# A change to a kernel

A Trainium2 kernel in Tile. Each change is traced through the code before it is run; then its result is given, and at the end why.

## The inputs

From the reference program:

~~~python
D_MODEL = 1024
BATCH = 1
SEQ = 256
DEPTH = 2
N_MEM = 256
D_MIX = D_MODEL
CONV_HEADS = 4
CONV_DIM = D_MIX // 4
CONV_WIDTH = 3
REC_HEADS = 4
REC_DIM = D_MIX // 2
REC_HEAD_DIM = REC_DIM // REC_HEADS
REC_EXPAND = 128
REC_FDIM = REC_HEADS * REC_EXPAND
CHUNK = 64
POOL_DIM = D_MIX - CONV_DIM - REC_DIM
POOL_WINDOWS = (2, 4, 8, 16)
POOL_GROUP = POOL_DIM // len(POOL_WINDOWS)
D_IN = 3 * CONV_DIM + 2 * REC_FDIM + 2 * REC_DIM + POOL_DIM
CA_HEADS = 4
CA_HEAD_DIM = D_MODEL // CA_HEADS
D_FF = 2816
ALPHA = (2.0 * DEPTH) ** 0.25
BETA = (8.0 * DEPTH) ** -0.25
LN_EPS = 1e-5
RMS_EPS = 1e-6
kernel_name = 'hymba_style_conv_hgrn2_pool_hybrid'
_drawn_inputs = setup_inputs
def setup_inputs(seed: int = 0) -> dict:
    key = jax.random.key(seed)
    ks = jax.random.split(key, 24)
    f32 = jnp.float32
    nrm = lambda k, shp, sc: jax.random.normal(k, shp, f32) * sc
    return {
        'x': nrm(ks[0], (BATCH, SEQ, D_MODEL), 1.0),
        'mem': nrm(ks[1], (BATCH, N_MEM, D_MODEL), 1.0),
        'ffn1_gate': nrm(ks[2], (DEPTH, D_MODEL, D_FF), BETA * D_MODEL ** -0.5),
        'ffn1_up': nrm(ks[3], (DEPTH, D_MODEL, D_FF), BETA * D_MODEL ** -0.5),
        'ffn1_down': nrm(ks[4], (DEPTH, D_FF, D_MODEL), BETA * D_FF ** -0.5),
        'w_in': nrm(ks[5], (DEPTH, D_MODEL, D_IN), D_MODEL ** -0.5),
        'conv_w': nrm(ks[6], (DEPTH, CONV_WIDTH, CONV_DIM), CONV_WIDTH ** -0.5),
        'rec_lb': nrm(ks[7], (DEPTH, REC_FDIM), 0.5),
        'rec_norm_g': 1.0 + nrm(ks[8], (DEPTH, REC_DIM), 0.02),
        'pool_w': nrm(ks[9], (DEPTH, len(POOL_WINDOWS), POOL_GROUP, POOL_GROUP), POOL_GROUP ** -0.5),
        'pool_scale': 1.0 + nrm(ks[10], (DEPTH, POOL_DIM), 0.02),
        'w_out': nrm(ks[11], (DEPTH, D_MIX, D_MODEL), BETA * D_MIX ** -0.5),
        'ca_q': nrm(ks[12], (DEPTH, D_MODEL, D_MODEL), D_MODEL ** -0.5),
        'ca_k': nrm(ks[13], (DEPTH, D_MODEL, D_MODEL), D_MODEL ** -0.5),
        'ca_v': nrm(ks[14], (DEPTH, D_MODEL, D_MODEL), BETA * D_MODEL ** -0.5),
        'ca_o': nrm(ks[15], (DEPTH, D_MODEL, D_MODEL), BETA * D_MODEL ** -0.5),
        'ffn2_gate': nrm(ks[16], (DEPTH, D_MODEL, D_FF), BETA * D_MODEL ** -0.5),
        'ffn2_up': nrm(ks[17], (DEPTH, D_MODEL, D_FF), BETA * D_MODEL ** -0.5),
        'ffn2_down': nrm(ks[18], (DEPTH, D_FF, D_MODEL), BETA * D_FF ** -0.5),
        'ln_g': 1.0 + nrm(ks[19], (DEPTH, 4, D_MODEL), 0.02),
        'ln_b': nrm(ks[20], (DEPTH, 4, D_MODEL), 0.02),
    }
def setup_inputs(seed=0):
    import zlib
    import numpy as np
    out = dict(_drawn_inputs(seed))
    spreads = {}
    factors = {'rec_norm_g': 8.0, 'pool_scale': 8.0}
    for name, (base, spread) in spreads.items():
        noise = np.random.default_rng([zlib.crc32(name.encode()), seed]).standard_normal(out[name].shape)
        drawn = base * np.exp(spread * noise) if base else spread * noise
        out[name] = __import__('jax').numpy.asarray(drawn.astype(out[name].dtype))
    for name, factor in factors.items():
        out[name] = (out[name] * factor).astype(out[name].dtype)
    return out
~~~

## The kernel

This version passes the check below. Parts that the changes do not touch are left out, as marked.

~~~python
from contextlib import ExitStack, nullcontext
import concourse.bass as bass
import concourse.tile as tile
from concourse import mybir
from concourse._compat import with_exitstack
from concourse.masks import make_identity
F32 = mybir.dt.float32
F32R = mybir.dt.float32r
U8 = mybir.dt.uint8
AF = mybir.ActivationFunctionType
ALU = mybir.AluOpType
AX = mybir.AxisListType
E = mybir.EngineType
PSUM = bass.MemoryType.PSUM
P = 128
DEPTH = 2
SEQ = 256
DM = 1024
DFF = 2816
NT = SEQ // P
NK = DM // P
HEADS = 4
ALPHA = (2.0 * DEPTH) ** 0.25
LN_EPS = 1e-5
RMS_EPS = 1e-6
CHUNK = 512
LEVELS = (1, 2, 4, 8, 16, 32, 64)
WINDOWS = (2, 4, 8, 16)
PAD = 16
class Halves:
    def __init__(self):
        self.tiles = [None, None]
    def __getitem__(self, at):
        k = at[1]
        if isinstance(k, slice):
            n = k.start // 4
            return self.tiles[n][(at[0], slice(k.start - 4 * n, k.stop - 4 * n), *at[2:])]
        return self.tiles[k // 4][(at[0], k % 4, *at[2:])]
class Weights:
    def __init__(self, hi, lo, per, todo):
        self.hi, self.lo, self.per, self.todo = hi, lo, per, todo
    def at(self, k, cols):
        j, kk = divmod(k, self.per)
        return self.hi[j][:, kk, cols], self.lo[j][:, kk, cols]
@with_exitstack
def model(ctx: ExitStack, tc: tile.TileContext, t: dict, out: bass.AP):
    nc = tc.nc
    cst = ctx.enter_context(tc.tile_pool(name="cst", bufs=1))
    wp = ctx.enter_context(tc.tile_pool(name="wp", bufs=1))
    sm = ctx.enter_context(tc.tile_pool(name="sm", bufs=2))
    ps = ctx.enter_context(tc.tile_pool(name="ps", bufs=4, space=PSUM))
    def acc(shape=(P, 2, SEQ), tag="acc"):
        return ps.tile(list(shape), F32, tag=tag, name=tag)
    loads, normed, lows = [], [], []
    def split(hi, lo, src):
        nc.scalar.copy(hi, src)
        lows.append(nc.vector.tensor_tensor(lo, src, hi.bitcast(F32), op=ALU.subtract))
    def load(src, k0, nk, c0, ncol, fine=False, dealt=False, across=False):
        hi, lo, todo = [], [], []
        step = 2048 // ncol
        for a in range(k0, k0 + nk, step):
            half = step // 2
            raw = [
                wp.tile([P, 1024], F32, tag="raw", name="raw", bufs=6).rearrange("p (k c) -> p k c", c=ncol)
                for _ in range(2)
            ]
            part = 1 if fine else half
            for b in range(0, step, part):
                to = raw[b // half][:, b % half : b % half + part, :]
                if dealt:
                    c, u = divmod(a // 2, 2)
                    at = slice(c * CHUNK + 2 * P * b, c * CHUNK + 2 * P * (b + 1))
                    rows = src[at, c0 : c0 + ncol].rearrange("(p u) c -> p u c", u=2)[:, u, :]
                    loads.append(nc.sync.dma_start(to[:, 0, :], rows))
                elif across:
                    rows = src[:, c0 : c0 + ncol].rearrange("(p k) c -> p k c", p=P)
                    loads.append(nc.sync.dma_start(to, rows[:, a + b : a + b + part, :]))
                else:
                    loads.append(nc.sync.dma_start(
                        to, src[(a + b) * P : (a + b + part) * P, c0 : c0 + ncol].rearrange("(k p) c -> p k c", p=P)
                    ))
            for s in range(2):
                h = wp.tile([P, 1024], F32R, tag="whi", name="whi", bufs=8)
                w = wp.tile([P, 1024], F32R, tag="wlo", name="wlo", bufs=8)
                h = h.rearrange("p (k c) -> p k c", c=ncol)
                w = w.rearrange("p (k c) -> p k c", c=ncol)
                r = raw[s]
                if fine:
                    todo += [(h[:, b, :], w[:, b, :], r[:, b, :]) for b in range(half)]
                else:
                    split(h, w, r)
                hi.append(h)
                lo.append(w)
        return Weights(hi, lo, half, todo)
    def halves(a):
        return a.rearrange(
            "p (h c) -> p h c" if len(a.shape) == 2 else "p r (h c) -> p r h c", h=2
        )
    def product(o, w, x, start, stop, more=False):
        x = x.rearrange("p (h c) -> p c h" if len(x.shape) == 2 else "p r (h c) -> p r c h", h=2)
        o = o.rearrange("p (c h) -> p c h" if len(o.shape) == 2 else "p r (c h) -> p r c h", h=2)
        nc.tensor.matmul(o, w, x, start=start, stop=stop, skip_group_check=more)
    def sums(o):
        return o.rearrange("p (c h) -> p h c" if len(o.shape) == 2 else "p r (c h) -> p r h c", h=2)
    def mm_cols(w, cols, x):
        o = acc()
        for k in range(NK - 1):
            product(o, w.at(k, cols)[0], x[:, k], k == 0, False)
        for k in range(NK):
            product(o[:, 0, :], w.at(k, cols)[1], x[:, k, 0, :], False, False)
        product(o, w.at(NK - 1, cols)[0], x[:, NK - 1], False, True)
        return sums(o)
    def add(dst, o):
        dst = dst if len(dst.shape) == 3 else halves(dst)
        nc.scalar.copy(dst, o[:, 1])
        nc.vector.tensor_tensor(dst, o[:, 0], dst, op=ALU.add)
    def mm_rows(o, xh, xl, wh, wl, start, stop, more=False):
        product(o, xh, wh, start, False, more)
        product(o, xh, wl, False, False, more)
        product(o, xl, wh, False, stop, more)
    def tok(i):
        return slice(i * P, (i + 1) * P)
    prm = cst.tile([P, 32], F32, name="prm")
    invc = cst.tile([P, 2, PAD], F32, name="invc")
    lbs = cst.tile([P, DEPTH, HEADS], F32, name="lbs")
    oml = cst.tile([P, DEPTH, HEADS], F32, name="oml")
    nhalf = cst.tile([P, 16], F32, name="nhalf")[:, 0:HEADS]
    h = [cst.tile([P, DM], F32, name=f"h{i}") for i in range(NT)]
# ... lines 129 to 131 left out
    idn = cst.tile([P, P], F32, name="idn")
    make_identity(nc, idn)
    pdn = cst.tile([P, P], F32, name="pdn")
    nc.gpsimd.tensor_copy(pdn.rearrange("p (r b) -> p b r", b=4), idn.rearrange("p (b r) -> p b r", b=4))
    jdn = cst.tile([P, P], F32, name="jdn")
    nc.gpsimd.memset(jdn, 0.0)
    nc.gpsimd.affine_select(
        out=jdn, in_=jdn, compare_op=ALU.not_equal, fill=1.0, base=1 - P, pattern=[[1, P]], channel_multiplier=1
    )
    xT = cst.tile([P, NK, 2, SEQ], F32R, name="xT")
    mT = Halves()
    xTh, xTl = xT[:, :, 0, :], xT[:, :, 1, :]
    early_rows, early_memory = (cst.tile([P, 2048], F32, tag=f"mT{n}", name=f"early{n}") for n in range(2))
    kTh = cst.tile([P, NK, SEQ], F32R, name="kTh")
    kTl = cst.tile([P, NK, SEQ], F32R, name="kTl")
    def transposed_half(src, i, j, dh, dl, unit=idn, keep=None):
        pt = acc((P, 4, P))
        for k in range(4):
            nc.tensor.transpose(pt[:, k, :], src[:, (4 * j + k) * P : (4 * j + k + 1) * P], unit)
        split(dh[:, 4 * j : 4 * j + 4, tok(i)], dl[:, 4 * j : 4 * j + 4, tok(i)], pt)
        if keep:
            nc.scalar.copy(keep[j], pt)
    def transposed(src, i, dh, dl, unit=idn, keep=None):
        for j in range(2):
            transposed_half(src, i, j, dh, dl, unit, keep)
    def load_memory(mp, behind):
        m = early_memory.rearrange("p (b j k) -> p k b j", b=8, k=NK)
        with tc.issue_after(behind.ins):
            for a in range(4):
                nc.gpsimd.dma_start(
                    early_memory[a * 32 : a * 32 + 32].rearrange("p (b f) -> p b f", b=8),
                    t["mem"][0, :, a * 256 : (a + 1) * 256].rearrange("(b i) f -> i b f", i=32),
                )
        def later():
            for n in range(2):
                turned = mp.tile([P, NT, CHUNK], F32, tag="up", name="turned", bufs=1)
                for k in range(2):
                    nc.vector.transpose(
                        turned[:, k, :].rearrange("p (k b j) -> p k b j", k=2, j=32),
                        m[:, 4 * n + 2 * k : 4 * n + 2 * k + 2],
                    )
                mT.tiles[n] = cst.tile([P, 4, 2, SEQ], F32R, tag=f"mT{n}", name=f"mT{n}")
                for k in range(2):
                    d = slice(4 * n + 2 * k, 4 * n + 2 * k + 2)
                    split(mT[:, d, 0, :], mT[:, d, 1, :], turned[:, k, :].rearrange("p (k t) -> p k t", k=2))
        return later
    wpool = cst.tile([P, DEPTH, 2, P], F32, name="wpool")
    consts = cst.tile([P, 256], F32, name="consts")
    idc = consts[:, 0:32]
    masks = consts[:, 32:72].bitcast(U8).rearrange("p (b n c) -> p b n c", b=NT, c=16)
    nc.gpsimd.memset(nhalf, -0.5)
    cw = prm[:, 0:12].rearrange("p (l k j) -> p l k j", l=DEPTH, j=2)
    ng = prm[:, 20:28].rearrange("p (l h) -> p l h", l=DEPTH)
    psc = prm[:, 28:32].rearrange("p (l j) -> p l j", l=DEPTH)
    def small_parameters(op):
        spare = early_rows[:, 0:DM]
        rows = spare[:, 0:P]
        nc.gpsimd.memset(rows, 0.0)
        nc.gpsimd.dma_start(rows[0:12, :], t["conv_w"].rearrange("l k (j p) -> (l k j) p", p=P))
        nc.gpsimd.dma_start(rows[12:20, :], t["rec_lb"].rearrange("l (h p) -> (l h) p", p=P))
        nc.gpsimd.dma_start(rows[20:28, :], t["rec_norm_g"].rearrange("l (h p) -> (l h) p", p=P))
        nc.gpsimd.dma_start(rows[28:32, :], t["pool_scale"].rearrange("l (j p) -> (l j) p", p=P))
        nc.gpsimd.memset(wpool, 0.0)
        for g in range(2):
            q = slice(g * 64, g * 64 + 64)
            nc.gpsimd.dma_start(
                wpool[q, :, :, q].rearrange("r l j c -> r (l j) c"),
                t["pool_w"].rearrange("l (j g) r c -> g r (l j) c", g=2)[g],
            )
        narrow = [c for c in LEVELS if c < 32]
        mf = spare[:, P : P + NT * len(narrow) * 64].rearrange("p (b n c) -> p b n c", b=NT, c=64)
        nc.gpsimd.memset(mf, 1.0)
        for b in range(NT):
            for n, c in enumerate(narrow):
                m = mf[:, b, n, :].rearrange("p (a c) -> p a c", c=c)
# ... lines 207 to 218 left out
        cnt = op.tile([P, 2, PAD], F32, name="cnt", bufs=1)
        wcol = op.tile([P, 2], F32, name="wcol", bufs=1)
# ... lines 221 to 226 left out
        def later():
            pt = acc((P, P))
            nc.tensor.transpose(pt, rows, idn)
            nc.vector.tensor_copy(prm, pt[:, 0:32])
            for j in range(2):
                nc.vector.tensor_scalar_min(cnt[:, j, :], cnt[:, j, :], wcol[:, j : j + 1])
            nc.vector.reciprocal(invc, cnt)
            lb = [prm[:, 12:16], prm[:, 16:20]]
            mx = op.tile([P, HEADS], F32, name="mx", bufs=1)
            nc.vector.tensor_tensor(mx, lb[0], lb[1], op=ALU.max)
            e = op.tile([P, DEPTH, HEADS], F32, name="e", bufs=1)
            s = op.tile([P, HEADS], F32, name="s", bufs=1)
            for l in range(DEPTH):
                nc.vector.tensor_tensor(e[:, l, :], lb[l], mx, op=ALU.subtract)
            nc.scalar.activation(e, e, AF.Exp)
            nc.vector.tensor_tensor(s, e[:, 0, :], e[:, 1, :], op=ALU.add)
            nc.vector.reciprocal(s, s)
            for l in range(DEPTH):
                nc.vector.tensor_tensor(e[:, l, :], e[:, l, :], s, op=ALU.mult)
            nc.vector.tensor_tensor(lbs[:, 0, :], e[:, 0, :], e[:, 0, :], op=ALU.subtract)
            nc.vector.tensor_tensor(s, e[:, 0, :], e[:, 1, :], op=ALU.add)
            nc.vector.tensor_tensor(lbs[:, 1, :], s, e[:, 0, :], op=ALU.subtract)
            nc.vector.tensor_scalar(oml, lbs, -1.0, 1.0, op0=ALU.mult, op1=ALU.add)
        return later, made
    def ln_params(l, n):
        g = wp.tile([P, DM], F32, tag="lng", name="lng")
        b = wp.tile([P, DM], F32, tag="lnb", name="lnb")
        nc.sync.dma_start(g, t["ln_g"][l, n : n + 1, :].to_broadcast([P, DM]))
        nc.sync.dma_start(b, t["ln_b"][l, n : n + 1, :].to_broadcast([P, DM]))
        return g, b
    squares = kTh[:, 4:8, :].rearrange("p k c -> p (k c)")
    def finish(mm, y, scale, gb, units, last=False, junk=None):
        g, b = gb
        for i in range(NT):
            st = sm.tile([P, 4, 6], F32, tag="st", name="st")
            pieces, size = [slice(0, 512), slice(512, DM)], 512
            if last and i == NT - 1:
                pieces, size = [slice(0, 512), slice(512, 768), slice(768, DM)], 256
                c = slice(512, DM)
                v = halves(h[i][:, c])
                nc.vector.scalar_tensor_tensor(v, v, ALPHA / scale, sums(y[i][1]), op0=ALU.mult, op1=ALU.add)
            for c in pieces:
                n = c.start // 512
                v = halves(h[i][:, c])
                if len(pieces) == 3 and n:
                    o = acc((P, 256))
                    mm(i, n, slice(c.start - 512, c.stop - 512), o, None)
                    nc.vector.tensor_tensor(v, v, sums(o), op=ALU.add)
                else:
                    mm(
                        i, n, slice(0, 512), None,
                        None if last or not i or not n else lambda: transposed(h[0], 0, xTh, xTl, units[0]),
                    )
                    nc.vector.scalar_tensor_tensor(
                        v, v, ALPHA / scale, sums(y[i][n]), op0=ALU.mult, op1=ALU.add,
                        accum_out=None if junk is None else st[:, n, 0:1],
                    )
                for d in range(c.start, c.stop, size):
                    if junk is None:
                        nc.vector.bn_stats(st[:, d // size, :], h[i][:, d : d + size])
            mv = sm.tile([P, 2], F32, tag="mv", name="mv")
            rs = sm.tile([P, 1], F32, tag="rs", name="rs")
            if junk is not None:
                nc.vector.tensor_scalar(
                    mv[:, 0:1], st[:, 0, 0:1], st[:, 1, 0:1], -1.0 / DM, op0=ALU.add, op1=ALU.mult
                )
                nc.scalar.activation(junk, h[i], AF.Square, bias=mv[:, 0:1], accum_out=mv[:, 1:2])
                nc.vector.tensor_scalar(rs, mv[:, 1:2], 1.0 / DM, LN_EPS / scale / scale, op0=ALU.mult, op1=ALU.add)
            else:
                nc.vector.bn_aggr(mv, st[:, 0 : DM // size, :])
                nc.vector.tensor_scalar_add(rs, mv[:, 1:2], LN_EPS / scale / scale)
            nc.gpsimd.tensor_tensor(rs, rs, nhalf[:, 0:1], op=ALU.pow)
            cs = [slice(0, 512), slice(512, DM)]
            for c in cs:
                nc.vector.scalar_tensor_tensor(
                    h[i][:, c], h[i][:, c], mv[:, 0:1], g[:, c],
                    op0=ALU.subtract if junk is None else ALU.add, op1=ALU.mult,
                )
            for c in pieces:
                normed.append(nc.vector.scalar_tensor_tensor(
                    h[i][:, c], h[i][:, c], rs, b[:, c], op0=ALU.mult, op1=ALU.add
                ))
                if last:
# ... lines 310 to 312 left out
    def project_back(slabs, late, gb, scale, unit, between=lambda: None):
# ... lines 314 to 316 left out
        def mm(u, i, k, n):
            if u not in made:
                made[u] = slabs[u]()
            w, xh, xl = made[u]
            wh, wl = w.at(k, slice(n * 512, n * 512 + 512))
            mm_rows(
                y[i][n], xh[:, k, tok(i)], xl[:, k, tok(i)], wh, wl,
                u == 0 and k == 0, u == total - 1 and k == 1,
            )
        for u in range(total - late):
# ... lines 327 to 331 left out
        def tail(i, n, cols, alone, between):
            for u in range(total - late, total):
                if between is not None and u == total - late + 1:
                    between()
                for k in range(2):
                    mm(u, i, k, n)
        return finish(tail, y, scale, gb, (unit, unit), junk=squares if unit is pdn else None)
    def ffn(l, name, n, pend=None, last=False, early=None):
        gate, up, down = (t[f"{name}_{x}"][l] for x in ("gate", "up", "down"))
        with tc.tile_pool(name="ffn", bufs=2, reuse_waits="tile") as fp:
            acts = []
            def act_tiles():
                ah = fp.tile([P, 4, SEQ], F32R, tag="ah", name="ah", bufs=3)
                al = fp.tile([P, 4, SEQ], F32R, tag="al", name="al", bufs=3)
                return ah, al
            def products(o, w, i, k):
                wh, wl = w.at(k, slice(0, CHUNK))
                mm_rows(o, xTh[:, k, tok(i)], xTl[:, k, tok(i)], wh, wl, k == 0, k == NK - 1)
            def all_products(w):
                o = [acc((P, CHUNK)) for _ in range(NT)]
                for a in range(0, NK, 2):
                    for i in range(NT):
                        for k in range(a, a + 2):
                            products(o[i], w, i, k)
                return o
            def activations():
                return fp.tile([P, NT, CHUNK], F32, tag="sg", name="sg", bufs=1)
            def ordered(v):
                return v.rearrange("p (a k j) -> p a k j", a=4, j=32)
            def in_order(o):
                return o.rearrange("p (a j k) -> p a k j", a=4, j=32)
            def activate(s, i, og):
                nc.scalar.activation(ordered(s[:, i, :]), in_order(og), AF.Silu)
            def gated(s, i, ou):
                v = ordered(s[:, i, :])
                nc.vector.tensor_tensor(v, in_order(ou), v, op=ALU.mult)
            def turn(s):
                ah, al = act_tiles()
                x = fp.tile([P, 4, NT, P], F32, tag="dealt", name="dealt", bufs=1)
                for a in range(4):
                    nc.sync.dma_start(x[a * 32 : a * 32 + 32], s[:, :, a * P : (a + 1) * P])
                d = fp.tile([P, NT, 4, P], F32, tag="up", name="square", bufs=1)
                for i in range(NT):
                    nc.vector.transpose(
                        d[:, i].rearrange("p k (b r) -> p b k r", b=4),
                        x[:, :, i, :].rearrange("p b (k j) -> p b k j", k=4),
                    )
                d = d.rearrange("p i k t -> p k i t")
                split(*(y.rearrange("p k (i t) -> p k i t", i=NT) for y in (ah, al)), d)
                return ah, al
            def first():
                s = activations()
                wg = load(gate, 0, NK, 0, CHUNK, fine=pend is None)
                wu = load(up, 0, NK, 0, CHUNK) if pend is not None else None
                if pend is None:
                    idle = kTh[:, 0:2, :].rearrange("p k c -> p (k c)")
                    nc.vector.memset(idle.bitcast(F32), 0.0)
                    def busy(n):
                        for _ in range(n):
                            nc.tensor.matmul(blank, idle[:, 0:P], idle, start=True, stop=True)
                    with tc.manual_schedule(engines={E.Activation, E.DVE, E.PE}):
                        blank = acc((P, 512), "dn")
                        og = [acc((P, CHUNK), "dn") for _ in range(NT)]
                        def group(k, *tiles):
                            wh, wl = wg.at(k, slice(0, CHUNK))
                            for i in tiles:
                                xh, xl = xTh[:, k, tok(i)], xTl[:, k, tok(i)]
                                product(og[i], xh, wh, k == 0, False)
                                product(og[i], xl, wh, False, False)
                                product(og[i], xh, wl, False, k == NK - 1)
                        def turn_x(i, j):
                            pt = acc((P, 4, P))
                            for k in range(4):
                                nc.tensor.transpose(pt[:, k, :], h[i][:, (4 * j + k) * P : (4 * j + k + 1) * P], pdn)
                            whole.append((q[(2, 3, 0, 1)[2 * i + j]], pt))
                            return lambda: split(
                                *(x[:, 4 * j : 4 * j + 4, tok(i)] for x in (xTh, xTl)), pt
                            )
# ... lines 410 to 412 left out
                        busy(1)
                        parts.append(turn_x(0, 1))
                        busy(1)
                        parts.append(turn_x(1, 0))
                        parts.append(turn_x(1, 1))
                        parts[0]()
                        split(*wg.todo[0])
                        split(*wg.todo[1])
                        parts[2]()
                        split(*wg.todo[2])
                        parts[1]()
                        split(*wg.todo[3])
                        parts[3]()
                        group(0, 0)
# ... lines 427 to 429 left out
                        for k in range(2, NK):
                            if k + 2 < NK:
                                split(*wg.todo[k + 2])
                            if k < 6:
                                nc.scalar.copy(*whole[k - 2])
                            group(k, 0, 1)
                    wu = load(up, 0, NK, 0, CHUNK)
                    bx.extend(blocks_of_x())
                    ou = all_products(wu)
# ... lines 439 to 441 left out
                else:
                    for i in range(NT):
# ... lines 444 to 448 left out
                        for k in range(NK):
                            if i == 0 and k == NK // 2:
                                pend(q[0:2])
                            products(ou, wu, i, k)
                        gated(s, i, ou)
                return turn(s)
            def hidden(c0, between=lambda: None):
                s = activations()
                o = all_products(load(gate, 0, NK, c0, CHUNK))
                for i in range(NT):
                    activate(s, i, o[i])
                between()
                o = all_products(load(up, 0, NK, c0, CHUNK))
                for i in range(NT):
                    gated(s, i, o[i])
                return turn(s)
            def blocks_of_x():
                for n, i, j in ((2, 0, 0), (3, 0, 1)) if early is None else ():
                    part = (slice(None), slice(4 * j, 4 * j + 4), tok(i))
                    nc.vector.tensor_tensor(q[n], xTh[part].bitcast(F32), xTl[part].bitcast(F32), op=ALU.add)
                parts = [
                    tuple(y[:, 2 * n : 2 * n + 2, :].rearrange("p k (h t) -> p (k h) t", t=P) for y in (kTh, kTl))
                    for n in range(4)
                ]
                for n, o, a, b, op in (
                    (0, 1, 0, 1, ALU.subtract), (2, 0, 2, 0, ALU.subtract), (1, 2, 1, 2, ALU.subtract), (3, 3, 3, 2, ALU.add)
                ):
                    nc.vector.tensor_tensor(q[o], q[a], q[b], op=op)
                    split(*parts[n], q[o])
                return parts
            def by_seven(c0, bx, between):
                def rows_by_columns(r):
                    return r.rearrange("p (k c) -> p k c", c=CHUNK)
                def pieces(*tags):
                    return [
                        rows_by_columns(
                            (fp if "spare" in g else wp).tile([P, DM], F32, tag=g, name="raw", bufs=6 if g == "raw" else 1)
                        )
                        for g in tags
                    ]
                def block(m, j, to):
                    for i in range(2):
                        k = 4 * j + 2 * i
                        loads.append(nc.sync.dma_start(
                            to[i], m[k * P : (k + 2) * P, c0 : c0 + CHUNK].rearrange("(k p) c -> p k c", p=P)
                        ))
                    return to
                homes = [("spare0", "spare1"), ("lng", "lnb"), ("raw", "raw")]
                n = sevens.index(c0 // CHUNK)
                w00 = block(gate, 0, pieces(*homes[n % 3]))
                w01 = block(up, 0, pieces(*homes[(n + 1) % 3]))
                w10 = block(gate, 1, pieces("spare2", "raw"))
                def parts_of(r, plus=None):
                    hi, lo = [], []
                    for i in range(2):
                        if plus is not None:
                            nc.vector.tensor_tensor(r[i], r[i], plus[i], op=ALU.add)
                        h = wp.tile([P, 1024], F32R, tag="whi", name="whi", bufs=8)
                        w = wp.tile([P, 1024], F32R, tag="wlo", name="wlo", bufs=8)
                        h, w = (rows_by_columns(x) for x in (h, w))
                        split(h, w, r[i])
                        hi.append(h)
                        lo.append(w)
                    return Weights(hi, lo, 2, [])
                def part_of_x(i, j):
                    d = slice(4 * j, 4 * j + 4)
                    return xTh[:, d, tok(i)], xTl[:, d, tok(i)]
                def run(o, x, w, more=False):
                    for k in range(4):
                        wh, wl = w.at(k, slice(0, CHUNK))
                        mm_rows(o, x[0][:, k, :], x[1][:, k, :], wh, wl, k == 0 and not more, k == 3, more)
                def put(o, a, op, b):
                    nc.vector.tensor_tensor(ordered(o), in_order(a), ordered(b), op=op)
                s = activations()
                ef = fp.tile([P, NT, CHUNK], F32, tag="up", name="halves", bufs=1)
                e, f = ef[:, 0, :], ef[:, 1, :]
                def taken(o, bank):
                    nc.scalar.copy(ordered(o), in_order(bank))
                def more(to, m, j):
                    for i in range(2):
                        k = 4 * j + 2 * i
                        nc.gpsimd.dma_start(
                            to[i], m[k * P : (k + 2) * P, c0 : c0 + CHUNK].rearrange("(k p) c -> p k c", p=P),
                            accum_op=ALU.add,
                        )
                o = [acc((P, CHUNK)) for _ in range(3)]
                run(o[0], part_of_x(0, 0), parts_of(w00))
                taken(s[:, 0, :], o[0])
                run(o[1], bx[0], parts_of(w00, w01))
                more(w01, up, 1)
                run(o[2], part_of_x(0, 1), parts_of(w10))
                between[0]()
                put(s[:, 0, :], o[2], ALU.add, s[:, 0, :])
                w11 = block(up, 1, pieces(*homes[(n + 2) % 3]))
                run(o[0], bx[1], parts_of(w00, w11), True)
                more(w00, gate, 1)
                taken(e, o[0])
                between[1]()
                nc.scalar.activation(s[:, 0, :], s[:, 0, :], AF.Silu)
                put(e, o[1], ALU.subtract, e)
                run(o[0], bx[2], parts_of(w01), True)
                taken(f, o[0])
                o.append(acc((P, CHUNK)))
                run(o[3], bx[3], parts_of(w11))
                put(f, o[1], ALU.subtract, f)
                run(o[0], part_of_x(1, 1), parts_of(w00), True)
                def left():
                    activate(s, 1, o[0])
                    put(e, o[3], ALU.add, e)
                    nc.vector.tensor_tensor(s, s, ef, op=ALU.mult)
                    return turn(s)
                return left
            def last_hidden(c0):
                ah, al = act_tiles()
                s = activations()[:, 0, :].rearrange("p (j c) -> p j c", j=2)
                r = fp.tile([P, NT, CHUNK], F32, tag="up", name="up", bufs=1)[:, 0, :].rearrange("p (j c) -> p j c", j=2)
                for m, o in ((gate, s), (up, r)):
                    w = load(m, 0, NK, c0, 2 * P)
                    for j in range(2):
                        add(o[:, j, :], mm_cols(w, slice(j * P, (j + 1) * P), xT))
                    if m is gate:
                        nc.scalar.activation(s, s, AF.Silu)
                nc.vector.tensor_tensor(s, r, s, op=ALU.mult)
                for j in range(2):
                    split(
                        *(x[:, j, :].rearrange("p (i b r) -> p i b r", i=2, b=4) for x in (ah, al)),
                        s[:, j, :].rearrange("p (i r b) -> p i b r", i=2, b=4),
                    )
                return ah, al
            def slab(c, u):
                w = load(down, c * 4 + 2 * u, 2, 0, DM, dealt=c < len(chunks) - 1)
                ah, al = acts[c]
                return w, ah[:, 2 * u : 2 * u + 2, :], al[:, 2 * u : 2 * u + 2, :]
            sevens = (2, 4)
            bx = []
            if early is None:
                d = [fp.tile([P, DM], F32, tag=f"spare{n}", name="quarters", bufs=1) for n in range(2)]
            else:
                d = [wp.tile([P, DM], F32, tag=g, name="quarters") for g in ("lng", "lnb")]
            q = [d[n // 2].rearrange("p (n k t) -> p n k t", n=2, t=P)[:, n % 2] for n in range(4)]
            chunks = [(c, min(CHUNK, DFF - c)) for c in range(0, DFF, CHUNK)]
            def rows_of(a, i, k, m, first, final, cols=slice(0, 512), alone=None):
                w, ah, al = a
                wh, wl = w.at(k, slice(m * 512 + cols.start, m * 512 + cols.stop))
                o = ys[i][m] if alone is None else alone
                mm_rows(o, ah[:, k, tok(i)], al[:, k, tok(i)], wh, wl, first, final)
            def both(c, u):
                a = slab(c, u)
                for i in range(NT):
                    for k in range(2):
                        for m in range(2):
                            apart = last and i == m == k == u == 1 and c == 3
                            rows_of(a, i, k, m, c == u == k == 0, apart)
            todo = [(c, u) for c in range(4) for u in range(2)]
            later = (0, 0, 0, 2, 0, 2) if early is None else (0, 1, 0, 1, 0, 2)
            for c, (c0, ncol) in enumerate(chunks):
                if not c:
                    acts.append(first())
                    ys = [[acc((P, 512), "dn") for _ in range(2)] for _ in range(NT)]
                elif c in sevens:
                    left = by_seven(c0, bx, [lambda: both(*todo.pop(0)), lambda: both(*todo.pop(0))])
                else:
                    acts.append(hidden(c0) if ncol == CHUNK else last_hidden(c0))
                if c == 1 and early is None:
                    bx.extend(blocks_of_x())
                if c == max(sevens) + 1:
                    gb = ln_params(l, n)
                if c == 1 and early is not None:
                    with tc.issue_after(loads[-1].ins):
                        rest = early(fp)
                if c == 3 and early is not None:
                    with tc.issue_after(lows[-1].ins):
                        rest[0]()
                    nc.gpsimd.tensor_copy(early_memory[:, 0:2048:256], acts[2][0][:, 0, 0:8].bitcast(F32))
                    turn_memory = load_memory(fp, loads[-1])
                if c == 5 and early is not None:
                    with tc.issue_after(lows[-1].ins):
                        turn_memory()
                if c in sevens:
                    acts.append(left())
                else:
                    for _ in range(later[c]):
                        both(*todo.pop(0))
            end = [slab(4, 0), slab(4, 1), slab(5, 0)]
            def tail(i, m, cols, alone, between):
                for u, a in enumerate(end):
                    if between is not None and u == 1:
                        between()
                    for k in range(2):
                        first = alone is not None and u == 0 and k == 0
                        rows_of(a, i, k, m, first, u == 2 and k == 1, cols, alone)
            return finish(tail, ys, 0.5, gb, (idn, jdn) if name == "ffn1" else (pdn, pdn), last, None if last else squares)
    def keys(l, c, between={}):
        w = load(t["ca_k"][l], 0, NK, c * CHUNK, CHUNK, across=True)
        for p in range(2):
            o = sm.tile([P, 2, SEQ], F32, tag="sums", name="sums", bufs=1)
            for j in range(2):
                between.get(4 * p + 2 * j, lambda: None)()
                add(o[:, j, :], mm_cols(w, slice((2 * p + j) * P, (2 * p + j + 1) * P), mT))
            d = slice(4 * c + 2 * p, 4 * c + 2 * p + 2)
            split(kTh[:, d, :], kTl[:, d, :], o)
    def values(l, c, vh, vl, between={}):
        w = load(t["ca_v"][l], 0, NK, c * CHUNK, CHUNK, across=True)
        for i in range(NT):
            o = acc((P, 512))
            for k in range(NK):
                if k % 2 == 0:
                    between.get(4 * i + k // 2, lambda: None)()
                wh, wl = w.at(k, slice(0, CHUNK))
                mm_rows(o, mT[:, k, 0, tok(i)], mT[:, k, 1, tok(i)], wh, wl, k == 0, k == NK - 1)
            d = slice(c * CHUNK, (c + 1) * CHUNK)
            split(halves(vh[:, i, d]), halves(vl[:, i, d]), sums(o))
    def mixer(l, fill):
        w_in = t["w_in"][l]
        with tc.tile_pool(name="mix", bufs=1, reuse_waits="tile") as mp:
            def columns(c0, ncol, take, behind=lambda p: None, after=None):
                with tc.issue_after(after) if after is not None else nullcontext():
                    w = load(w_in, 0, NK, c0, ncol)
                for j in range(ncol // P):
                    take(j, mm_cols(w, slice(j * P, (j + 1) * P), xT))
                    if j % 2:
                        behind(j // 2)
                    yield
            f = mp.tile([P, NT, HEADS, P], F32, tag="f", name="f")
            q = mp.tile([P, NT, HEADS, P], F32, tag="q", name="q")
            k = mp.tile([P, NT, HEADS, P], F32, name="k")
            v = mp.tile([P, NT, 512], F32, name="v")
            AT = mp.tile([P, NT, HEADS, P], F32, name="AT")
            nc.gpsimd.memset(AT, 0.0)
            square = mp.tile([P, NT, HEADS, 32], F32, name="square")
            def ev_f(p):
                c = slice(2 * p, 2 * p + 2)
                nc.scalar.activation(f[:, :, c, :], f[:, :, c, :], AF.Sigmoid)
                for hh in (2 * p, 2 * p + 1):
                    nc.vector.tensor_scalar(
                        f[:, :, hh, :], f[:, :, hh, :], oml[:, l, hh : hh + 1], lbs[:, l, hh : hh + 1],
                        op0=ALU.mult, op1=ALU.add,
                    )
                nc.vector.tensor_scalar(
                    k[:, :, 2 * p : 2 * p + 2, :], f[:, :, 2 * p : 2 * p + 2, :], -1.0, 1.0,
                    op0=ALU.mult, op1=ALU.add,
                )
            for _ in columns(1280, 512, lambda j, o: add(f[:, :, j, :], o), ev_f, normed[-1].ins):
                pass
            for _ in columns(768, 512, lambda j, o: add(q[:, :, j, :], o)):
                pass
            gb = ln_params(l, 1)
            def values_by_halves():
                w = load(w_in, 0, NK, 1792, 512)
                for i in range(NT):
                    o = acc((P, 512))
                    for kk in range(NK):
                        wh, wl = w.at(kk, slice(0, 512))
                        mm_rows(o, xTh[:, kk, tok(i)], xTl[:, kk, tok(i)], wh, wl, kk == 0, kk == NK - 1)
                        if kk == NK // 2 - 1:
                            yield
                    nc.scalar.copy(halves(v[:, i, :]), sums(o))
                    yield
            def add_forward(dst, o):
                r = mp.tile([P, NT, P], F32, tag="half", name="half")
                nc.scalar.copy(r, o[:, 1])
                nc.vector.tensor_tensor(dst[:, 0:P], o[:, 0, 0], r[:, 0], op=ALU.add)
                nc.vector.tensor_tensor(dst[:, P:], o[:, 0, 1, ::-1], r[:, 1, ::-1], op=ALU.add)
            pu = mp.tile([P, 2, PAD + SEQ], F32, name="pu")
            nc.gpsimd.memset(pu[:, :, 0:PAD], 0.0)
            def window(n, name):
                return mp.tile([P, 2, PAD + SEQ], F32, tag=f"pw{n}", name=name)
            def in_window(n, name):
                return window(n, name).rearrange("p a t -> p (a t)")[:, 0:512]
            cv = [mp.tile([P, 2, SEQ], F32, name=f"cv{j}") for j in range(2)]
            u = mp.tile([P, 2, 2 + SEQ], F32, name="u")
            nc.gpsimd.memset(u[:, :, 0:2], 0.0)
            def ev_g(p):
                nc.scalar.activation(sg[:, 2 * p : 2 * p + 2, :], sg[:, 2 * p : 2 * p + 2, :], AF.Sigmoid)
                for hh in (2 * p, 2 * p + 1):
                    nc.vector.tensor_scalar_mul(sg[:, hh, :], sg[:, hh, :], ng[:, l, hh : hh + 1])
            def between():
                yield from values_by_halves()
                yield from columns(2816, 256, lambda j, o: add_forward(pu[:, j, PAD:], o))
                yield from columns(0, 512, lambda j, o: add_forward(cv[j // 2][:, j % 2, :], o))
                yield from columns(512, 256, lambda j, o: add_forward(u[:, j, 2:], o))
            fill_in = between()
            def products_of_others(n):
                for _ in range(n):
                    next(fill_in)
# ... lines 734 to 736 left out
            def view(x, base, *dims, keep=False):
                return bass.AP(
                    tensor=x.tensor, offset=x.offset + base,
                    ap=[list(x.ap[0])] + [list(d) for d in dims if keep or d[1] > 1],
                )
            other = HEADS * P
            groups = [slice(32 * j, 32 * j + 32) for j in range(4)]
            q1 = mp.tile([P, NT, HEADS, P], F32, name="q1")
            nc.vector.tensor_tensor(q1, q, f, op=ALU.mult)
            qf, kf = q1[:, :, :, :], k[:, :, :, :]
            tots = [f.rearrange("p b h s -> p (b h s)")]
            def earlier_of_k(c):
                kc = mp.tile([P, HEADS, P], F32, tag="kc", name="kc", bufs=2)
                nc.scalar.copy(
                    kc.rearrange("p h (a w c) -> p w (h a) c", w=2, c=c),
                    view(kf, 0, (other + c, 2), (2 * c, HEADS * 64 // c), (1, c), keep=True),
                )
                return kc
            def later_of_q(c):
                qc = in_window(0, "qc").rearrange("p (b t) -> p b t", b=NT)
                nc.scalar.copy(
                    qc.rearrange("p b (a c) -> p b a c", c=c),
                    view(qf, c, (other - c, 2), (2 * c, HEADS * 64 // c), (1, c), keep=True),
                )
                return qc
            def later(j, c):
                at = (j * 32 // c ^ 1) * c
                return slice(at, at + c)
            def of_k(c):
                a = 64 // c
                na, tb = HEADS * a, other // c
                tot = tots[-1]
                k2 = view(kf, 0, (other + c, 2), (2 * c, na), (1, c))
                tk = bass.AP(
                    tensor=tot.tensor, offset=tot.offset + 1,
                    ap=[list(tot.ap[0]), [tb - 1, 2], [2, na]] + ([[0, c]] if c > 1 else []),
                )
                nc.vector.tensor_tensor(k2, k2, tk, op=ALU.mult)
            def of_q(c):
                a = 64 // c
# ... lines 777 to 782 left out
                )
                nc.vector.tensor_tensor(q2, q2, tq, op=ALU.mult)
                if c < 64:
                    nt = mp.tile([P, NT * na], F32, name=f"tot{c}")
                    t2 = tot.rearrange("p (a w) -> p a w", w=2)
                    nc.vector.tensor_tensor(nt, t2[:, :, 0], t2[:, :, 1], op=ALU.mult)
                    tots.append(nt[:, :])
            def attention_within(c, kc, qc=None):
                o = acc((P, HEADS, max(c, 32)), "dn")
                for hh in range(HEADS):
                    for j, g in enumerate(groups):
                        if c < 32:
                            if qc is None:
                                x = view(qf, hh * P + 32 * j + c, (other - c, 2), (2 * c, 16 // c), (1, c))
                            else:
                                x = qc[:, :, hh * 64 + j * 16 : hh * 64 + j * 16 + 16]
                        elif qc is None:
                            x = q1[:, j * 32 // c % 2, hh, later(j, c)]
                        else:
                            x = qc[:, j % 2, hh * 64 + j // 2 * 32 : hh * 64 + j // 2 * 32 + 32]
                        nc.tensor.matmul(o[g, hh, :], kc[:, hh, g], x, start=True, stop=True)
                return o
            def kept(n, c, o):
# ... lines 806 to 815 left out
                else:
                    for at in range(0, P, c):
                        g = slice(at, at + c)
                        nc.scalar.copy(AT[g, at // c % 2, :, later(at // 32, c)], o[g])
            kc = earlier_of_k(1)
            products_of_others(1)
# ... lines 822 to 852 left out
            w_gate = load(w_in, 0, NK, 2304, 512)
            def gate(j, o=None):
                add_forward(sg[:, j, :], mm_cols(w_gate, slice(j * P, (j + 1) * P), xT) if o is None else o)
                if j % 2:
                    ev_g(j // 2)
# ... lines 858 to 861 left out
            AX_ = in_window(1, "AX_").rearrange("p (h t) -> p h t", h=HEADS)
            nc.scalar.copy(AX_, o)
            sg = mp.tile([P, HEADS, SEQ], F32, tag="q", name="sg")
            yr = mp.tile([P, NT, HEADS, P], F32, tag="f", name="yr")
            def recurrence(i):
# ... lines 867 to 872 left out
                ss = sm.tile([P, HEADS], F32, tag="ss", name="ss")
# ... lines 874 to 878 left out
                def scaled():
                    y = yr[:, i].rearrange("p h t -> p (h t)")
                    nc.vector.tensor_tensor(
                        y.rearrange("p (a h j) -> p h a j", a=4, j=32),
                        o.rearrange("p h (a j) -> p h a j", j=32),
                        ss[:, :, None, None].to_broadcast([P, HEADS, 4, 32]), op=ALU.mult,
                    )
                    x = mp.tile([P, 4, HEADS, 32], F32, tag="kc", name="dealt", bufs=2)
                    for a in range(4):
                        nc.sync.dma_start(x[a * 32 : a * 32 + 32], y[:, a * P : (a + 1) * P])
                    return x
# ... lines 890 to 903 left out
            win = mp.tile([P, 2, SEQ], F32, name="win")
# ... lines 905 to 942 left out
            def slab(a):
                return lambda: (load(t["w_out"][l], a, 2, 0, DM), xTh[:, a : a + 2, :], xTl[:, a : a + 2, :])
            return project_back([slab(a) for a in (0, 6, 2, 4)], 3, gb, 1.0, idn)
    def attention(l, pend):
        scale = (DM // HEADS) ** -0.5
        with tc.tile_pool(name="att", bufs=1, reuse_waits="tile") as ap:
            qTh = ap.tile([P, NK, SEQ], F32R, name="qTh")
            qTl = ap.tile([P, NK, SEQ], F32R, name="qTl")
            vh = ap.tile([P, NT, DM], F32R, name="vh")
            vl = ap.tile([P, NT, DM], F32R, name="vl")
            es, pr = [None] * HEADS, [None] * HEADS
            def query(c, between=None):
                with tc.issue_after(normed[-1].ins):
                    w = load(t["ca_q"][l], 0, NK, c * CHUNK, CHUNK)
                for p in range(2):
                    o = sm.tile([P, 2, SEQ], F32, tag="sums", name="sums", bufs=1)
                    for j in range(2):
                        add(o[:, j, :], mm_cols(w, slice((2 * p + j) * P, (2 * p + j + 1) * P), xT))
                    d = slice(4 * c + 2 * p, 4 * c + 2 * p + 2)
                    split(qTh[:, d, :], qTl[:, d, :], o)
                    if between is not None and p == 0:
                        between()
            def weights(hh):
# ... lines 966 to 972 left out
                mx = sm.tile([P, NT], F32, tag="mx", name="mx")
                nc.vector.tensor_reduce(mx, o, axis=AX.X, op=ALU.max)
                nc.vector.tensor_scalar_mul(mx, mx, -scale)
                e = ap.tile([P, NT * SEQ], F32, tag="e", name="e", bufs=2)
                s = sm.tile([P, NT], F32, tag="sum", name="sum")
# ... lines 978 to 988 left out
            def deal(hh):
                e = es[hh]
                x = ap.tile([P, 4, 4, 32], F32, tag="dealt", name="dealt", bufs=2)
                for a in range(4):
                    nc.sync.dma_start(x[a * 32 : a * 32 + 32], e[:, a * P : (a + 1) * P])
                pr[hh] = x
            def turned(hh):
                if hh < 3:
                    pt = sm.tile([P, 2, SEQ], F32, tag="sums", name="square", bufs=1)
                else:
                    pt = ap.tile([P, NT * SEQ], F32, tag="e", name="e", bufs=2).rearrange("p (m t) -> p m t", m=2)
                nc.vector.transpose(pt.rearrange("p m (i b r) -> p b (m i) r", i=2, b=4), pr[hh])
                if hh < 2:
                    pTh = ap.tile([P, NT, SEQ], F32R, tag="pTh", name="pTh", bufs=2)
                    pTl = ap.tile([P, NT, SEQ], F32R, tag="pTl", name="pTl", bufs=2)
# ... lines 1004 to 1034 left out
            def others():
                pT.extend((turned(2), turned(3)))
                for hh in (2, 3):
                    mixed(hh, pT[hh])
            def slab(a):
                return lambda: (load(t["ca_o"][l], a, 2, 0, DM), xTh[:, a : a + 2, :], xTl[:, a : a + 2, :])
            return project_back([slab(a) for a in (0, 2, 4, 6)], 3, gb, 1.0, pdn, others)
    def beginnings(op):
        return small_parameters(op)
# ... lines 1044 to 1050 left out
_INS = [
# ... lines 1052 to 1054 left out
def kernel(**inputs):
# ... lines 1056 to 1060 left out
    for name in _INS:
        a = _np.ascontiguousarray(inputs[name])
        arrays[f"in_{name}_dram"] = a
        args[name] = nc.dram_tensor(
            f"in_{name}_dram", a.shape, mybir.dt.from_np(a.dtype), kind="ExternalInput"
        ).ap()
    out = nc.dram_tensor("out_0_dram", (1, SEQ, DM), F32, kind="ExternalOutput").ap()
# ... lines 1068 to 1072 left out
~~~

## The check

Each version is built for the chip and then run in the instruction-level simulator with its race detector on. The run must end, and the outputs must be finite and agree with the reference within bounds. A version can fail by a data race, a semaphore race, a deadlock, NaN or inf, wrong values, a read of memory that it has not written, or a refusal by the build. The simulator fills memory that was never written with NaN and refuses most reads of bytes that still belong to an earlier tile. Tile gives a tile its slot at its first write; tiles of one tag take their slots in the order in which the code first writes them, while other ready work may be reordered; a deadlock over slots is found when the kernel is built.

## Change 1, to the kernel above

~~~diff
--- before.py
+++ after.py
@@ -162,18 +162,16 @@
                     early_memory[a * 32 : a * 32 + 32].rearrange("p (b f) -> p b f", b=8),
                     t["mem"][0, :, a * 256 : (a + 1) * 256].rearrange("(b i) f -> i b f", i=32),
                 )
-        def later():
-            for n in range(2):
-                turned = mp.tile([P, NT, CHUNK], F32, tag="up", name="turned", bufs=1)
-                for k in range(2):
-                    nc.vector.transpose(
-                        turned[:, k, :].rearrange("p (k b j) -> p k b j", k=2, j=32),
-                        m[:, 4 * n + 2 * k : 4 * n + 2 * k + 2],
-                    )
+        turned = {}
+        def later(n, k):
+            if not k:
+                o = mp.tile([P, DM], F32, tag=("spare2", "spare0")[n], name="turned", bufs=1)
+                turned[n] = o.rearrange("p (k t) -> p k t", t=SEQ)
                 mT.tiles[n] = cst.tile([P, 4, 2, SEQ], F32R, tag=f"mT{n}", name=f"mT{n}")
-                for k in range(2):
-                    d = slice(4 * n + 2 * k, 4 * n + 2 * k + 2)
-                    split(mT[:, d, 0, :], mT[:, d, 1, :], turned[:, k, :].rearrange("p (k t) -> p k t", k=2))
+            o = turned[n][:, k : k + 2]
+            nc.vector.transpose(o.rearrange("p k (b j) -> p k b j", j=32), m[:, 4 * n + k : 4 * n + k + 2])
+            d = slice(4 * n + k, 4 * n + k + 2)
+            split(mT[:, d, 0, :], mT[:, d, 1, :], o)
         return later
     wpool = cst.tile([P, DEPTH, 2, P], F32, name="wpool")
     consts = cst.tile([P, 256], F32, name="consts")
@@ -555,15 +553,21 @@
                 def left():
                     activate(s, 1, o[0])
                     put(e, o[3], ALU.add, e)
-                    nc.vector.tensor_tensor(s, s, ef, op=ALU.mult)
+                    passed.append(nc.vector.tensor_tensor(s, s, ef, op=ALU.mult))
                     return turn(s)
                 return left
-            def last_hidden(c0):
+            def last_hidden(c0, turn=None):
                 ah, al = act_tiles()
                 s = activations()[:, 0, :].rearrange("p (j c) -> p j c", j=2)
                 r = fp.tile([P, NT, CHUNK], F32, tag="up", name="up", bufs=1)[:, 0, :].rearrange("p (j c) -> p j c", j=2)
                 for m, o in ((gate, s), (up, r)):
+                    if turn and m is gate:
+                        with tc.issue_after(passed[-1].ins):
+                            turn(0, 0)
                     w = load(m, 0, NK, c0, 2 * P)
+                    if turn and m is gate:
+                        with tc.issue_after(lows[-1].ins):
+                            turn(0, 2)
                     for j in range(2):
                         add(o[:, j, :], mm_cols(w, slice(j * P, (j + 1) * P), xT))
                     if m is gate:
@@ -574,12 +578,16 @@
                         *(x[:, j, :].rearrange("p (i b r) -> p i b r", i=2, b=4) for x in (ah, al)),
                         s[:, j, :].rearrange("p (i r b) -> p i b r", i=2, b=4),
                     )
+                for k in (0, 2) if turn else ():
+                    with tc.issue_after(lows[-1].ins):
+                        turn(1, k)
                 return ah, al
             def slab(c, u):
                 w = load(down, c * 4 + 2 * u, 2, 0, DM, dealt=c < len(chunks) - 1)
                 ah, al = acts[c]
                 return w, ah[:, 2 * u : 2 * u + 2, :], al[:, 2 * u : 2 * u + 2, :]
             sevens = (2, 4)
+            passed, turn_memory = [], None
             bx = []
             if early is None:
                 d = [fp.tile([P, DM], F32, tag=f"spare{n}", name="quarters", bufs=1) for n in range(2)]
@@ -608,7 +616,7 @@
                 elif c in sevens:
                     left = by_seven(c0, bx, [lambda: both(*todo.pop(0)), lambda: both(*todo.pop(0))])
                 else:
-                    acts.append(hidden(c0) if ncol == CHUNK else last_hidden(c0))
+                    acts.append(hidden(c0) if ncol == CHUNK else last_hidden(c0, turn_memory))
                 if c == 1 and early is None:
                     bx.extend(blocks_of_x())
                 if c == max(sevens) + 1:
@@ -621,9 +629,6 @@
                         rest[0]()
                     nc.gpsimd.tensor_copy(early_memory[:, 0:2048:256], acts[2][0][:, 0, 0:8].bitcast(F32))
                     turn_memory = load_memory(fp, loads[-1])
-                if c == 5 and early is not None:
-                    with tc.issue_after(lows[-1].ins):
-                        turn_memory()
                 if c in sevens:
                     acts.append(left())
                 else:
~~~

### Trace

1. The hunks, in the diff's order.
   - `load_memory`: `later()` becomes `later(n, k)`, with k in {0, 2}. `turned` moves from tag `up` to tags `spare2` and `spare0` of the passed pool, shape [P, 1024] F32. `mT.tiles[n]` (pool `cst`, tag `mT{n}`, bufs=1) is now created at k = 0. Each call does one transpose and one split.
   - `left()`: the result of the multiply is appended to `passed`.
   - `last_hidden(c0, turn=None)`: calls `turn(0, 0)` before the gate load, `turn(0, 2)` after it, and `turn(1, 0)` and `turn(1, 2)` at the end, each inside an `issue_after`.
   - `passed, turn_memory = [], None` is set up in `ffn`.
   - `last_hidden(c0, turn_memory)` replaces the old block at c == 5.

2. Names first. `chunks` has starts 0, 512, ..., 2560; the last has 256 columns, so c = 5 takes `last_hidden`. `turn_memory` is set at c == 3 when `early` is given and is None otherwise. `passed` gets its entries from `left()` at c = 2 and c = 4, so `passed[-1]` exists at c = 5. The parameter `turn` shadows the function `turn(s)`, but `last_hidden` does not call that function. The names resolve.

3. Shapes and indices. Old: `turned[:, k, :]` was 512 wide, viewed as (2, b, 32), with b = 8, and took `m[:, 4n+2k : 4n+2k+2]` for k = 0, 1. New: `turned[n][:, k : k + 2]` is [P, 2, 256], viewed as `p k (b j)` with b = 8, and takes `m[:, 4n+k : 4n+k+2]` for k = 0, 2.
   - n=0: d = 0:2, then 2:4.
   - n=1: d = 4:6, then 6:8.
   - `Halves.__getitem__` with start 4 gives tile 1, slice 0:2; with start 6, tile 1, slice 2:4.

   The same columns are covered. Both transpose operands are F32 in SBUF at partition 0, and the 32-column blocks stay whole.

4. Do the tags `spare2` and `spare0` have room and free slots? `by_seven` already creates [P, DM] F32 tiles with bufs=1 under those tags in `fp`: at n = 1 (c = 4), `w10 = block(gate, 1, pieces("spare2", "raw"))` and `w11 = block(up, 1, pieces(*homes[(n + 2) % 3]))` with `homes[0]` = spare0, spare1. Size and pool agree, so no space is added. The last readers of those tiles are the splits and adds inside `parts_of`, all written in `by_seven` at c = 4, before `last_hidden`. The two `turned` tiles can take those slots once the readers finish, and neither depends on c = 5 work.

5. First trips: `turn(0, 0)`, then `turn(0, 2)`. `mT.tiles[0]` has tag `mT0`, whose earlier tile is `early_rows` (n = 0 of the generator). The visible accesses of `early_rows` are in `small_parameters`: `spare`, `rows` and `mf`, with `nc.tensor.transpose(pt, rows, idn)` in its `later`, called by `rest[0]()` at c == 3. Some lines of that function are left out, but the function and the call are unchanged. These reads come before c = 5, so the first split into `mT0` can get its slot. The transpose of `turn(0, 2)` reads `m[:, 2:4]`, which is in `early_memory`, tag `mT1`. That slot is not yet contested. n = 0 closes.

6. The n = 1 trips need the same question: which tile holds `m`? `early_rows, early_memory = (cst.tile([P, 2048], F32, tag=f"mT{n}", name=f"early{n}") for n in range(2))` makes `early_memory` the tile with tag `mT1`. `cst` has bufs=1. `mT.tiles[1] = cst.tile([P, 4, 2, SEQ], F32R, tag=f"mT{n}", ...)` has the same tag, and 4·2·256·4 = 8192 bytes, the same as 2048·4. So both use one slot of 8 KiB, and the new tile's first write needs `early_memory` released. A release depends on every access of the tile.

7. In the removed code, for n = 1, both transposes stood in one `for k in range(2)` loop before the tile was created and before either split. Every read of `m` (4:6 and 6:8) therefore preceded the first write of `mT1`. That ordering is what the change touches.

8. Running the new calls by hand for n = 1:
   - `turn(1, 0)`: transpose of `m[:, 4:6]` into `turned[1][:, 0:2]`. Then `split(mT[:, 4:6, 0, :], mT[:, 4:6, 1, :], o)`: `nc.scalar.copy(hi, src)` is the first write of the `mT1` tile. It needs the slot, so it waits for the release of `early_memory`.
   - `turn(1, 2)`: `nc.vector.transpose(..., m[:, 6:8])` still reads `early_memory`. The view `m` is a strided view of that tile only, so no copy of columns 6:8 exists elsewhere.

   The release of `early_memory` therefore waits for the transpose of `turn(1, 2)`.

9. Could the scheduler move that transpose ahead of the split and so escape? Its output `turned[1][:, 2:4]` lies in a slot already held and disjoint from the first half, so data alone would allow the move. But the loop is `for k in (0, 2) if turn else (): with tc.issue_after(lows[-1].ins): turn(1, k)`. `lows[-1]` is read anew on each trip. At k = 2 it is the `nc.vector.tensor_tensor(lo, src, hi.bitcast(F32), ...)` that `turn(1, 0)` just appended. That is a VectorE instruction, and so is the transpose, so the edge applies: the transpose of (1, 2) must come after the subtract of (1, 0).

10. The subtract reads `hi`, written by the scalar copy of (1, 0), and itself writes the `mT1` tile. The circle closes:
    - scalar copy of (1, 0) needs slot `mT1`;
    - slot `mT1` needs the release of `early_memory`;
    - the release needs the transpose of (1, 2);
    - that transpose is placed after the subtract of (1, 0);
    - the subtract needs the scalar copy of (1, 0).

    No choice of ready work breaks it, since each link is a slot, an access or an explicit edge.

11. Does the path run at all? It needs `early` not None in one `ffn` call. `beginnings(op)` and the `early_memory` load exist for it, and `mT` is written nowhere else printed although `keys` and `values` read it. The calls themselves are in left-out lines, but without this path the memory would never be turned.

12. The remaining places, briefly. `issue_after(passed[-1].ins)` before `turn(0, 0)` points at c = 4 work already traced, with no circle. `turn(0, 2)` after the gate load hangs on that load's last subtract, whose `whi`/`wlo` slots are not held by memory turning. Appending to `passed` does not alter the multiply.

13. Weighing: the only fault found is the slot circle at n = 1, and it is certain on every schedule. It is met when the kernel is built, before any value, race or unwritten read could show. The forecast is a deadlock over the `mT1` slot between `early_memory` and `mT.tiles[1]`.

Verdict before the run: it deadlocks (chance of passing: 3 in 100).

### Result

The version deadlocked.

~~~text
DeadlockException: Deadlock detected!
Tile mT1_1458 (needed by I-1460, InstTensorCopy from kernel.py::56) is waiting for a slot of tag 'mT1' (without tag= or offset=, a tile's tag is its name) of pool 'cst' (bufs=1); all of that tag's slots are held by early1_91.
Tile acc_1844 (needed by I-1845, InstMatmult from kernel.py::102) is waiting for a slot of tag 'acc' (without tag= or offset=, a tile's tag is its name) of pool 'ps' (bufs=4); all of that tag's slots are held by acc_1715, acc_1734, acc_1756, acc_1789.
Tile wlo_1933 (needed by I-1935, InstTensorTensor from kernel.py::57) is waiting for a slot of tag 'wlo' (without tag= or offset=, a tile's tag is its name) of pool 'wp' (bufs=8); all of that tag's slots are held by wlo_1695, wlo_1699, wlo_1707, wlo_1711, wlo_1825, wlo_1829, wlo_1837, wlo_1841.
Tile whi_1944 (needed by I-1946, InstTensorCopy from kernel.py::56) is waiting for a slot of tag 'whi' (without tag= or offset=, a tile's tag is its name) of pool 'wp' (bufs=8); all of that tag's slots are held by whi_1706, whi_1710, whi_1824, whi_1828, whi_1836, whi_1840, whi_1932, whi_1936.
Tile raw_2052 (needed by I-2054, InstDMACopy from kernel.py::79) is waiting for a slot of tag 'raw' (without tag= or offset=, a tile's tag is its name) of pool 'wp' (bufs=6); all of that tag's slots are held by raw_1928, raw_1929, raw_1940, raw_1941, raw_2040, raw_2041.
Tile lng_3265 (needed by I-3267, InstDMACopy from kernel.py::252) is waiting for a slot of tag 'lng' (without tag= or offset=, a tile's tag is its name) of pool 'wp' (bufs=1); all of that tag's slots are held by lng_2028.
Tile lnb_3266 (needed by I-3268, InstDMACopy from kernel.py::253) is waiting for a slot of tag 'lnb' (without tag= or offset=, a tile's tag is its name) of pool 'wp' (bufs=1); all of that tag's slots are held by lnb_2029.
If the tiles on a line above must be live at the same time, raise bufs= for their tag or give some of them another tag.
  line 1073, in kernel: with tile.TileContext(nc) as tc:
~~~

## Trying a fix

Steps 8 to 10 found it: mT1_1458, first written by I-1460 (the copy in split, kernel.py::56), waits for early1_91, which the transpose of turn(1, 2) still reads. Both transposes must precede that split; the stalls on other tags appear to follow from this one.

~~~diff
--- before.py
+++ after.py
@@ -168,7 +168,11 @@
                 o = mp.tile([P, DM], F32, tag=("spare2", "spare0")[n], name="turned", bufs=1)
                 turned[n] = o.rearrange("p (k t) -> p k t", t=SEQ)
+                for c in (0, 2):
+                    nc.vector.transpose(
+                        turned[n][:, c : c + 2].rearrange("p k (b j) -> p k b j", j=32),
+                        m[:, 4 * n + c : 4 * n + c + 2],
+                    )
                 mT.tiles[n] = cst.tile([P, 4, 2, SEQ], F32R, tag=f"mT{n}", name=f"mT{n}")
             o = turned[n][:, k : k + 2]
-            nc.vector.transpose(o.rearrange("p k (b j) -> p k b j", j=32), m[:, 4 * n + k : 4 * n + k + 2])
             d = slice(4 * n + k, 4 * n + k + 2)
             split(mT[:, d, 0, :], mT[:, d, 1, :], o)
~~~

At turn(1, 0) both transposes now read early_memory before the first split writes mT1, so its release depends on nothing behind that split. turn(1, 2) is left with a split alone. Each turned tile already holds 4 × 256 columns, so no space is added. The remaining risk is a second circle over spare2 or spare0, hidden so far; their printed readers all end in by_seven, so a pass is likely. Chance of passing: 91 in 100.

The patched version passed the check.

The pass confirms that with both reads of a source half ahead of its first split the slots resolve; the patched version was not run on a chip. The patch cures the fault for the check. It gives up a little of the change: the second transpose of n = 0 also leaves `turn(0, 2)`, although `mT0` was `early_rows`' slot and had no circle. Confining the move to n = 1 would be narrower, but was not tested.

## Why change 1 failed

A tile that takes a single slot gets it at its first write, once every access of the old tile is done, so no such access may be ordered behind that write. The shared tag `mT1` with bufs=1 and the edge to a freshly appended `lows[-1]` broke this. Before the change, both n = 1 transposes stood ahead of the new tile and of either split, under one `issue_after`.

On a chip. The build stops while the instructions are being ordered, so no program exists and nothing reaches a chip.

The trace in hindsight. The forecast was right. Steps 8 to 10 hold and decide it, step 9 above all. Step 4's "neither depends on c = 5 work" holds for the readers that free the slots, but not for the first write of `turned[1]`: the edge of `turn(1, 0)` puts that transpose behind the last subtract of chunk 5. This adds no circle.

Recounted: 4·2·256·4 and 2048·4 are both 8192 bytes; chunk 5 starts at 2560 with 256 columns; `homes[(1 + 2) % 3]` is `homes[0]`.

Step 5 in part and step 11 rest on left-out lines: the omitted part of `small_parameters` and the calls that pass `early`. The result settles step 11, since the build reached the n = 1 split. The patched version keeps the `spare2` and `spare0` homes, the `passed[-1]` edge and all four `turn` calls in place, so the doubts of steps 4, 5 and 12 about slots and edges close under this check.

To carry over. When a conversion that reuses its source's single slot is cut into pieces, check that every read of the old tile can be scheduled without waiting for a write of the new one. Evaluate `lows[-1]` in each `issue_after` trip by hand, because an edge to the previous piece's subtract can close the cycle.
